# A change to a kernel

A Trainium2 kernel in raw Bass. Each change is traced through the code before it is run; then its result is given, and at the end why.

## The inputs

From the reference program:

~~~python
D_MODEL = 1024
BATCH = 1
SEQ = 256
DEPTH = 2
N_A_LAYERS = DEPTH // 2
N_B_LAYERS = DEPTH - N_A_LAYERS
NORM_EPS = 1e-6
MEM_LEN = 256
MEM_HEADS = 4
MEM_HEAD_DIM = D_MODEL // 8
MEM_WIDTH = MEM_HEADS * MEM_HEAD_DIM
SSD_HEAD_DIM = 64
SSD_INNER = 3 * D_MODEL // 2
SSD_HEADS = SSD_INNER // SSD_HEAD_DIM
SSD_GROUPS = 4
SSD_STATE = 128
CONV_WIDTH = 4
SSD_CHUNK = 128
DT_MIN = 1e-3
DT_MAX = 1e-1
CONV_CH = SSD_INNER + 2 * SSD_GROUPS * SSD_STATE
A_IN_WIDTH = SSD_INNER + CONV_CH + SSD_HEADS + MEM_WIDTH
A_MIX_WIDTH = SSD_INNER + MEM_WIDTH
HEAD_DIM = 64
Q_HEADS = D_MODEL // HEAD_DIM
KV_HEADS = 4
WINDOW = 128
ATTN_BLOCK = 128
ROT_DIM = HEAD_DIM // 4
ROPE_THETA = 500000.0
Q_WIDTH = Q_HEADS * HEAD_DIM
KV_WIDTH = KV_HEADS * HEAD_DIM
B_MIX_WIDTH = Q_WIDTH + MEM_WIDTH
N_EXPERT_GROUPS = 4
EXPERTS_PER_GROUP = 8
N_EXPERTS = N_EXPERT_GROUPS * EXPERTS_PER_GROUP
TOP_K_IN_GROUP = 2
D_EXPERT = D_MODEL // 2
kernel_name = 'yoco_ssd_swa_sink_memory_hmoe'
~~~

## The kernel

This version passes the check below. Parts that the changes do not touch are left out, as marked.

~~~python
from contextlib import ExitStack
import numpy as np
import concourse.bass as bass
from concourse import mybir
F32 = mybir.dt.float32
I32 = mybir.dt.int32
ALU = mybir.AluOpType
ACT = mybir.ActivationFunctionType
X = mybir.AxisListType.X
P = 128
D = 1024
KD = D // P
SEQ = 256
NT = SEQ // P
EPS = 1e-6
SSD_HEADS, SSD_GROUPS, HP = 24, 4, 64
HG = SSD_HEADS // SSD_GROUPS
INNER = SSD_HEADS * HP
GW = INNER // SSD_GROUPS
CONV_CH = INNER + 2 * SSD_GROUPS * P
NCONV = CONV_CH // P
MEM_HEADS = 4
MEM_SCALE = float(P) ** -0.5
Q_HEADS, KV_HEADS, HD, HALF_ROT = 16, 4, 64, 8
ATT_SCALE = float(HD) ** -0.5
NG, EG = 4, 8
# ... lines 27 to 32 stand in the diff
TOKS = 64
NBANK = 8
# ... lines 35 to 47 stand in the diff
    AT[_f] = (_n, _w)
    _n += _w
SMALL = _n
TILES_A, TILES_B = 15, 7
# ... lines 52 to 55 left out
UNITS_OF = units_of()
NU = len(UNITS_OF)
# ... lines 58 to 63 left out
        for half in range(2):
            for what in ("gate", "up"):
                jobs += [("expert", layer, u, what, half, q) for q in range(P // toks)]
        for half in range(2):
            jobs += [("expert", layer, u, "down", half, q) for q in range(P // toks)]
    return jobs
def place_jobs():
    at, uses = {}, [0] * SLOTS
    def put(job, slot):
        uses[slot] += 1
        at[job] = slot, uses[slot]
    free = list(range(OWN))
    for n in range(TILES_A):
        for half in range(2):
# ... lines 78 to 106 left out
def cut(ap, **sizes):
    (name, size), = sizes.items()
    return ap.rearrange(f"p ({name} z) -> p {name} z", **{name: size})
def spread_last(ap, n):
    return ap.rearrange("p (a o) -> p a o", o=1).broadcast_to([ap.shape[0], ap.shape[1], n])
def spread_mid(ap, n):
    return ap.rearrange("p (o a) -> p o a", o=1).broadcast_to([ap.shape[0], n, ap.shape[1]])
class Core:
    def __init__(self, nc, ins, out, ctx):
        self.nc, self.ins, self.out, self.ctx = nc, ins, out, ctx
        self.small = self.sb("small", SMALL)
        self.h = self.sb("h", NT * D)
        self.xs = self.sb("xs", NT * D)
        self.norm_ss = self.sb("norm_ss", 8)
        self.norm_r = self.sb("norm_r", 8)
# ... lines 122 to 128 left out
        self.units_done = self.sem("units_done")
# ... lines 130 to 136 left out
    def sb(self, name, n, ctx=None):
        return (ctx or self.ctx).enter_context(self.nc.sbuf_tensor(name, [P, n], F32))
# ... lines 139 to 141 left out
    def sem(self, name):
        return self.ctx.enter_context(self.nc.semaphore(name))
# ... lines 144 to 149 left out
        for (stage, _), sem in self.of_stage.items():
            if stage in stages:
                eng.sem_clear(sem)
    def f(self, name, a=0, b=None):
        at, w = AT[name]
        return self.small[:, at + a:at + (w if b is None else b)]
# ... lines 156 to 158 left out
    def cols_at(self, n, k):
        return cut(self.slot(("mixer", n, k // 4)), k=4)[:, k % 4, :]
    def rows_at(self, n, j):
        return cut(self.slot(("mixer", n, j // 2)), j=2)[:, j % 2, :]
    def wait_job(self, eng, job):
        slot, nth = JOB_AT[job]
        eng.wait_ge(self.w_loaded[slot], 16 * nth)
    def wait_tile(self, eng, n):
        for half in range(2):
            self.wait_job(eng, ("mixer", n, half))
    def load_job(self, sp, job, src):
        dst = self.slot(job)
        dst = dst.rearrange("p (a b) -> p a b", a=src.shape[1])
        sp.dma_start(dst, src).then_inc(self.w_loaded[JOB_AT[job][0]], 16)
    def source(self, n):
# ... lines 174 to 177 left out
        def rows(w, i):
# ... lines 179 to 199 left out
    def load_mixer_half(self, sp, n, half):
        src = self.source(n)
        size = src.shape[1] // 2
        self.load_job(sp, ("mixer", n, half), src[:, size * half:size * half + size, :])
    def load_mixer_tile(self, sp, n):
        for half in range(2):
            self.load_mixer_half(sp, n, half)
class Units:
    def __init__(self, core, order, freed, holds=None, first=0):
        self.core, self.freed = core, freed
        holds = holds or {}
        units = [key for key in order if key not in holds]
        self.at = {key: core.first_unit + i for i, key in enumerate(units)}
        assert len(self.at) == len(units)
        core.first_unit += len(units)
        held = [key for keys in holds.values() for key in keys]
        free, user, self.of, self.before = [*range(first, NBANK), *range(first)], {}, {}, {}
        for key in order:
            for k in holds.get(key, [key]):
                if k not in self.of:
                    bank = self.of[k] = free.pop(0)
                    self.before[k] = user.get(bank)
                    user[bank] = k
                    if k not in held:
                        free.append(bank)
            if held and key == held[-1]:
                free += [self.of[k] for k in held]
    def bank(self, key):
        return self.core.banks[self.of[key]]
    def wait_free(self, pe, key):
        if self.before[key]:
            pe.wait_ge(*self.freed(*self.before[key]))
    def wait_done(self, eng, key):
        eng.wait_ge(self.core.units_done, self.at[key] + 1)
def transposes(c, pe, out, blocks, last_inc=True):
    for i, block in enumerate(blocks):
        ins = pe.transpose(out[:, i * P:(i + 1) * P], block, c.f("ident"))
# ... lines 237 to 240 left out
        ins = pe.matmul(out[:, t * 256:(t + 1) * 256], cut(qT, h=4)[:, h, t * P:(t + 1) * P], cut(kT, h=4)[:, h, :],
                        start=True, stop=True)
# ... lines 243 to 245 left out
        ins = pe.matmul(out[:, 0:256], cut(v, m=2)[:, m, h * P:(h + 1) * P], cut(pT, m=2)[:, m, :],
                        start=(m == 0), stop=(m == 1))
# ... lines 248 to 255 left out
        ins = pe.matmul(U.bank(("out", q))[:, :], cut(mT, h=4)[:, h, (q // 2) * P:(q // 2) * P + P],
                        c.rows_at(n, h)[:, 512 * (q % 2):512 * (q % 2) + 512], start=(h == 0), stop=False)
    if h == 3:
        ins.then_inc(s["out_tile"], 1)
# ... lines 260 to 263 left out
        for half in halves:
# ... lines 265 to 273 left out
            some(1, m, (0, 1)).then_inc(s["out_tile"], 1)
    some(t, last, (i % 2,)).then_inc(c.units_done, 1)
    if i == 1:
        some(1, n, (0, 1)).then_inc(s["out_tile"], 1)
def project(c, pe, out, lhsT, rhs, n=KD):
    for k in range(n):
        ins = pe.matmul(out, lhsT(k), rhs(k), start=(k == 0), stop=(k == n - 1))
    ins.then_inc(c.units_done, 1)
class Norm:
    def __init__(self, c, src, at, by_act, by_dve, xs=None):
        self.c, self.src, self.by_act, self.by_dve = c, cut(src, t=NT), by_act, by_dve
        self.xs = cut((c.xs if xs is None else xs)[:, :], t=NT)
        self.ss, self.r = ([v[:, at + t:at + t + 1] for t in range(NT)] for v in (c.norm_ss, c.norm_r))
    def warm(self, act):
        act.activation(self.c.norm_r[:, 6:7], self.c.norm_ss[:, 4:5], ACT.Sqrt)
    def act(self, act, t, steps=3):
        act.activation(self.xs[:, t, :], self.src[:, t, :], ACT.Square, accum_out=self.ss[t]).then_inc(self.by_act, 1)
        act.wait_ge(self.by_dve, steps * t + 1)
        act.activation(self.r[t], self.ss[t], ACT.Sqrt).then_inc(self.by_act, 1)
    def dve(self, dve, t):
        dve.wait_ge(self.by_act, 2 * t + 1)
        dve.tensor_scalar(self.ss[t], self.ss[t], 1.0 / D, EPS, ALU.mult, ALU.add).then_inc(self.by_dve, 1)
        dve.wait_ge(self.by_act, 2 * t + 2)
        dve.reciprocal(self.r[t], self.r[t]).then_inc(self.by_dve, 1)
        dve.wait_ge(self.by_dve, 3 * t + 2)
        dve.tensor_scalar(self.xs[:, t, :].rearrange("q (k p) -> q p k", k=KD), self.src[:, t, :].rearrange("q (p k) -> q p k", k=KD),
                          self.r[t], None, ALU.mult).then_inc(self.by_dve, 1)
# ... lines 301 to 303 left out
def norm_T_units(c, pe, out, i, xs=None):
    xs = (c.xs if xs is None else xs)[:, :].rearrange("q (t k p) -> q t k p", t=NT, k=KD)
    transposes(c, pe, out, [xs[:, t, 2 * i + kk, :] for kk in range(2) for t in range(NT)])
class Router:
    UNITS = [("out", 0), ("out", 1), ("x2T", 0), ("x2T", 1), ("out", 2), ("router", 0), ("out", 3), ("x2T", 2), ("x2T", 3),
             ("router", 1), ("places", 0)]
    SEMS = "h_new n2_act n2_dve x2T_act x2T_dve rw_ready rt_dve rt_act counted"
# ... lines 311 to 313 left out
        self.c, self.U, self.s, self.layer, self.xnT = c, U, s, layer, xnT
        self.ss, self.r = ([v[:, 4 + t:5 + t] for t in range(NT)] for v in (c.norm_ss, c.norm_r))
# ... lines 316 to 323 left out
        return cut(self.xnT, k=KD)[:, 4 * (i % 2):4 * (i % 2) + 4, P * (i // 2):P * (i // 2) + P]
    def pool_weights(self, pool):
        c, w = self.c, self.c.f(f"route_w{self.layer}")
        pool.tensor_tensor(cut(w, k=KD), cut(w, k=KD), spread_last(c.f(f"ffn_rows{self.layer}"), NG + NE), ALU.mult).then_inc(self.s["rw_ready"], 1)
    def act(self, act, key):
        c, U, s = self.c, self.U, self.s
        kind, i = key
        if kind == "x2T" and i % 2 == 0:
            t = i // 2
            U.wait_done(act, key)
            act.activation(self.x2T(i), cut(U.bank(key), k=4), ACT.Copy).then_inc(s["x2T_act"], 1)
            act.wait_ge(s["h_new"], 2 * t + 2)
            h, xs = cut(c.h, t=NT)[:, t, :], cut(c.xs[:, :], t=NT)[:, t, :]
            act.activation(xs, h, ACT.Square, accum_out=self.ss[t]).then_inc(s["n2_act"], 1)
            act.wait_ge(s["n2_dve"], 2 * t + 1)
            act.activation(self.r[t], self.ss[t], ACT.Sqrt).then_inc(s["n2_act"], 1)
            act.wait_ge(s["n2_dve"], 2 * t + 2)
            act.activation(xs.rearrange("q (k p) -> q p k", k=KD), h.rearrange("q (p k) -> q p k", k=KD), ACT.Copy,
                           scale=self.r[t]).then_inc(s["n2_act"], 1)
        elif kind == "places":
            act.wait_ge(s["rt_dve"], self.GROUP_LOGITS)
            act.activation(self.ge, self.ge, ACT.Exp).then_inc(s["rt_act"], 1)
            act.wait_ge(s["rt_dve"], self.TOP_TWO)
            act.activation(self.ed, self.dd, ACT.Exp).then_inc(s["rt_act"], 1)
    def pe(self, pe, key):
        c, U, s = self.c, self.U, self.s
        kind, i = key
# ... lines 351 to 373 left out
    def dve(self, dve, key):
        c, U, s = self.c, self.U, self.s
        kind, i = key
        if kind == "out":
            U.wait_done(dve, key)
            hq = c.h[:, 512 * i:512 * i + 512]
            dve.tensor_tensor(hq, hq, U.bank(key)[:, :], ALU.add).then_inc(s["h_new"], 1)
        elif kind == "x2T" and i % 2:
            t = i // 2
            U.wait_done(dve, key)
            dve.tensor_copy(self.x2T(i), cut(U.bank(key), k=4)).then_inc(s["x2T_dve"], 1)
            dve.wait_ge(s["n2_act"], 3 * t + 1)
            dve.tensor_scalar(self.ss[t], self.ss[t], 1.0 / D, EPS, ALU.mult, ALU.add).then_inc(s["n2_dve"], 1)
            dve.wait_ge(s["n2_act"], 3 * t + 2)
            dve.reciprocal(self.r[t], self.r[t]).then_inc(s["n2_dve"], 1)
        elif kind == "router":
            U.wait_done(dve, key)
            dve.wait_ge(s["n2_dve"], 2 * i + 2)
            dve.scalar_tensor_tensor(out=cut(self.lg, t=NT)[:, i, :], in0=U.bank(key)[:, 0:NG + NE], scalar=self.r[i],
                                     in1=c.f(f"route_b{self.layer}"), op0=ALU.mult, op1=ALU.add).then_inc(s["rt_dve"], 1)
            if i == NT - 1:
                self.choose(dve)
    def choose(self, dve):
        c, U, s = self.c, self.U, self.s
        n = [self.LOGITS]
        def step(ins, used_next=True):
            n[0] += 1
            ins.then_inc(s["rt_dve"], 1)
            if used_next:
                dve.wait_ge(s["rt_dve"], n[0])
# ... lines 404 to 408 left out
        index8 = c.f("index8").rearrange("p (a b e) -> p a b e", a=1, b=1).broadcast_to([P, NT, NG, EG])
# ... lines 410 to 412 left out
        step(dve.tensor_reduce(cut(self.m1, t=NT), lg, X, ALU.max), False)
# ... lines 414 to 424 left out
        step(dve.tensor_reduce(cut(self.i_, t=NT), eq, X, ALU.min), False)
# ... lines 426 to 432 left out
        step(dve.scalar_tensor_tensor(out=l2, in0=o1, scalar=NEG, in1=lg, op0=ALU.mult, op1=ALU.add))
        step(dve.tensor_reduce(cut(self.m2, t=NT), l2, X, ALU.max))
        step(dve.tensor_tensor(eq, l2, per_group(self.m2), ALU.is_ge))
        step(dve.tensor_tensor(eq, eq, index8, ALU.mult))
        step(dve.tensor_reduce(cut(self.i_, t=NT), eq, X, ALU.min))
# ... lines 438 to 444 left out
        step(dve.tensor_reduce(self.gs, cut(self.ge, t=NT), X, ALU.add))
# ... lines 446 to 449 left out
        step(dve.tensor_tensor(cut(self.w1, t=NT), cut(self.w1, t=NT), spread_last(self.gs, NG), ALU.mult))
# ... lines 451 to 455 left out
        key = ("places", 0)
# ... lines 457 to 461 left out
def mixer_a(c):
    ctx = ExitStack()
# ... lines 464 to 472 stand in the diff
        xbcT = sb("xbcT", NCONV * SEQ)
        zs, xtok, xdt, xd, bt, memnT, mkT, mv = c.carve_late(NT * INNER, NT * INNER, 2 * GW, 2 * GW, 512, KD * SEQ, 1024, 1024)
        xdt, xd = ([v[:, i * GW:(i + 1) * GW] for i in range(2)] for v in (xdt, xd))
        xnT = sb("xnT", KD * SEQ)
        mem = memnT
        qT = sb("qT", 1024)
        mT = qT
# ... lines 480 to 488 stand in the diff
        dtx, t_, s_, s2, dt, adt = dtb
        ea, eac, toend, acum = sb("ea", 24), sb("eac", 24), sb("toend", 24), sb("acum", 48)
# ... lines 491 to 499 stand in the diff
        for i in range(len(steps) + 1):
            if i < 8:
                order += [("cb", i), ("A", 2 * i), ("A", 2 * i + 1)]
            order += between[i]
            if i >= 1:
                order += [("st", i - 1)] if i <= 4 else [("yo", i - 5)]
                order += [("yd", i - 1)]
# ... lines 507 to 526 stand in the diff
                return c.units_done, U.at["conv", 4 * n + 3] + 1
            if n < 8:
                return c.units_done, U.at["z", 2 * (n - 5) + 1] + 1
            last = {8: ("q", 3), 9: ("mk", 3), 10: ("mv", 1)}
            if n in last:
                return c.units_done, U.at[last[n]] + 1
            if n < 14:
                return s["out_tile"], n - 10
# ... lines 535 to 541 stand in the diff
        late_free = [U.at["yT", 7]] * 4 + [U.at["mk", 3], U.at["pv", 3]]
# ... lines 543 to 556 stand in the diff
                        sp.wait_ge(*tile_used(prev[1]))
                    c.load_mixer_half(sp, n, half)
            for job in expert_jobs(0)[:FIRST_JOBS]:
                prev, slot = before(job), JOB_AT[job][0]
                if prev:
                    sp.wait_ge(*tile_used(prev[1]))
                else:
                    sp.wait_ge(c.units_done, late_free[slot - OWN] + 1)
# ... lines 565 to 573 stand in the diff
                    R.act(act, key)
                    continue
                if key in squares_at:
                    act.wait_ge(c.units_done, U.at["st", 3] + 1)
                    for st in squares_at[key]:
                        act.wait_ge(s["y_dve"], 2 * st + 2 if st < 4 else 8 + 4 * (st - 4) + 4)
                        if st >= 2:
                            act.wait_ge(s["g_act"], st - 1)
                        act.activation(sq[st % 2], cut(zs, t=NT)[:, st // 4, GW * (st % 4):GW * (st % 4) + GW], ACT.Square,
                                       accum_out=gss[:, st:st + 1]).then_inc(s["g_act"], 1)
                if key == ("outm", 1):
                    act.wait_ge(s["g_dve"], 1)
# ... lines 586 to 610 stand in the diff
                    act.activation(cut(zs, t=NT)[:, i % 2, 512 * (i // 2):512 * (i // 2) + 512], bank[:, :], ACT.Silu).then_inc(s["z_ev"], 1)
                elif kind == "xtok":
                    U.wait_done(act, key)
                    act.activation(cut(xtok, t=NT)[:, i // 3, 512 * (i % 3):512 * (i % 3) + 512], bank[:, :], ACT.Copy).then_inc(s["xtok_ev"], 1)
                elif kind == "bt":
                    U.wait_done(act, key)
                    act.activation(bt[:, :], bank[:, :], ACT.Copy).then_inc(s["bt_ev"], 1)
                elif kind == "ac":
                    act.wait_ge(s["ac_dve"], 2)
                    act.activation(eac[:, :], acum[:, 24:48], ACT.Exp).then_inc(s["ac_act"], 1)
                    act.activation(toend[:, :], toend[:, :], ACT.Exp).then_inc(s["ac_act"], 1)
                elif kind == "q":
                    U.wait_done(act, key)
                    act.activation(cut(qT, h=4)[:, i, :], bank[:, 0:256], ACT.Copy).then_inc(s["q_ev"], 1)
# ... lines 625 to 643 left out
                elif kind == "pT":
                    U.wait_done(act, key)
                    act.activation(pTs, bank[:, :], ACT.Copy).then_inc(s["pt_ev"], 1)
                elif kind == "pv":
                    U.wait_done(act, key)
                    act.activation(cut(mT, h=4)[:, i, :], bank[:, 0:256], ACT.Copy).then_inc(s["pv_ev"], 1)
                elif kind == "yT" and i % 2 == 0:
                    U.wait_done(act, key)
                    for b in range(3):
# ... lines 653 to 660 stand in the diff
        @block.gpsimd
        def _(pool):
            n = [0]
            def step(ins):
                n[0] += 1
                ins.then_inc(s["pool_x"], 1)
            pool.wait_ge(ld_small, 16)
            R.pool_weights(pool)
            pool.wait_ge(s["dt_dve"], 17)
            pool.wait_ge(s["ac_act"], 2)
            pool.wait_ge(s["conv_act"], NCONV)
            for st, (ch, gr) in enumerate(steps):
                pool.wait_ge(s["xtok_ev"], 3 * ch + 3)
                if st >= 2:
                    pool.wait_ge(c.units_done, U.at["yd", st - 2] + 1)
                    pool.wait_ge(s["y_dve"], 2 * (st - 2) + 1 if st - 2 < 4 else 8 + 4 * (st - 6) + 3)
# ... lines 677 to 684 left out
                                        spread_last(c.f("d_skip", HG * gr, HG * gr + HG), HP), ALU.mult))
        def pool_done(st, what):
            base = 3 * st if st < 4 else 12 + 2 * (st - 4)
# ... lines 688 to 694 stand in the diff
                    continue
# ... lines 696 to 724 stand in the diff
                    if i % 2 == 0:
                        c.wait_tile(pe, n)
                    x, t = cut(memnT if kind == "mv" else xnT, k=KD), i % 2
                    project(c, pe, out[:, :], lambda k: x[:, k, t * P:(t + 1) * P], lambda k: c.cols_at(n, k))
                elif kind == "xtok":
                    ch, j = i // 3, 4 * (i % 3)
                    pe.wait_ge(s["conv_act"], j + 4)
                    transposes(c, pe, out, [cut(xbcT, j=NCONV)[:, j + q, ch * P:(ch + 1) * P] for q in range(4)])
                elif kind == "bt":
                    pe.wait_ge(s["conv_act"], NCONV)
                    transposes(c, pe, out, [cut(xbcT, j=NCONV)[:, 12 + q, 0:P] for q in range(4)])
                elif kind == "ac":
                    pe.wait_ge(s["dt_dve"], 17)
# ... lines 738 to 755 stand in the diff
                    attend_scores(c, pe, out, qT, mkT, i)
                elif kind == "pT":
                    pe.wait_ge(s["sm_dve"], 2 * i + 2)
                    transposes(c, pe, out, [cut(ex[i % 2], t=NT)[:, t, m * P:(m + 1) * P] for m in range(2) for t in range(NT)])
                elif kind == "pv":
                    pe.wait_ge(s["pt_ev"], i + 1)
                    pe.wait_ge(s["mv_ev"], 2)
                    attend_values(c, pe, out, mv, pTs, i)
                elif kind == "st":
                    pe.wait_ge(s["bt_ev"], 1)
                    pe.wait_ge(s["pool_x"], pool_done(i, "xw"))
                    pe.matmul(out[:, 0:GW], cut(bt, g=4)[:, i, :], xw[i % 2][:, :], start=True, stop=True).then_inc(c.units_done, 1)
                elif kind == "yo":
                    pe.wait_ge(s["st_ev"], i + 1)
                    pe.matmul(out[:, 0:GW], cut(xbcT, j=NCONV)[:, 16 + i, P:2 * P], cut(state, g=4)[:, i, :],
                              start=True, stop=True).then_inc(c.units_done, 1)
# ... lines 772 to 789 left out
        def _(dve):
            def chain(signal, start=0):
                n = [start]
                def step(ins):
                    n[0] += 1
# ... lines 795 to 802 stand in the diff
                dve.tensor_tensor(cut(E[i % 4], h=3), cut(E[i % 4], h=3), spread_mid(cbm[(i // 2) % 2][:, :], 3),
                                  ALU.mult).then_inc(s["m_dve2"], 1)
            for key in order:
# ... lines 806 to 809 left out
                if key == ("outm", 1):
# ... lines 811 to 815 left out
                    for st, (ch, gr) in enumerate(steps):
                        z = cut(zs, t=NT)[:, ch, GW * gr:GW * gr + GW]
# ... lines 818 to 824 stand in the diff
                    dve.wait_ge(ld_small, 16)
                    step(dve.tensor_tensor(cut(dtx, t=NT), cut(bank[:, 0:48], t=NT), spread_mid(c.f("dt_bias"), NT), ALU.add))
# ... lines 827 to 836 left out
                    step(dve.tensor_scalar(dt[:, :], dtx[:, :], 0.0, None, ALU.max))
                    step(dve.scalar_tensor_tensor(out=dt[:, :], in0=t_[:, :], scalar=2.0, in1=dt[:, :], op0=ALU.mult, op1=ALU.add))
# ... lines 839 to 849 stand in the diff
                                                      in1=a[:, back:], op0=ALU.mult, op1=ALU.add))
                elif kind == "ac":
# ... lines 852 to 855 left out
                elif kind == "memT":
                    dve.wait_ge(s["memT_ev"], 2 * i + 2)
                    dve.tensor_tensor(cut(c.memT1[:, :], k=KD)[:, 2 * i:2 * i + 2, :], cut(bank[:, :], k=2), spread_last(c.f("mem_norm1", 2 * i, 2 * i + 2), SEQ),
                                      ALU.mult).then_inc(s["mem1_dve"], 1)
# ... lines 860 to 862 left out
                elif kind == "cb":
                    U.wait_done(dve, key)
# ... lines 865 to 876 stand in the diff
                    else:
                        dve.wait_ge(s["cb_dve"], (i - 1) // 2 + 1)
# ... lines 879 to 881 left out
                elif kind == "sc":
                    U.wait_done(dve, key)
                    step = chain(s["sm_max"], 2 * i)
                    if i >= 2:
                        dve.wait_ge(c.units_done, U.at["pT", i - 2] + 1)
# ... lines 887 to 893 left out
                elif kind == "yd":
                    ch, gr = steps[i]
# ... lines 896 to 914 left out
class Experts:
# ... lines 916 to 925 left out
    def allocate(self, ctx):
        c, layer = self.c, self.layer
        sb = lambda name, n: c.sb(f"e{layer}_{name}", n, ctx)
# ... lines 929 to 944 left out
    def job_source(self, job, quad):
        if job[0] == "mem":
            _, i, half = job
            return self.c.ins["mem_w_kv"][1].rearrange("(p k) c -> p k c", k=KD)[:, 4 * half:4 * half + 4, 512 * i:512 * i + 512]
        _, _, u, what, half, q = job
        return self.weights(quad[UNITS_OF[u][0]] * IN_QUAD + (UNITS_OF[u][1] + q), what, half)
    def released(self, job):
        if job[0] == "mem":
            return self.s["side_done"], 2 * job[1] + 2
        _, layer, u, what, half, _ = job
# ... lines 955 to 965 left out
    def load_over(self, sp, p, n):
        q = n % 2
        if n < 8:
            half, what = n // 4, ("gate", "up")[n // 2 % 2]
            dst, loaded = cut(self.over_tile(n), k=4), self.o[f"gu{half}_loaded"]
        else:
            half, what = (n - 8) // 2, "down"
            dst, loaded = cut(self.over_tile(n), j=2), self.o[f"down{half}_loaded"]
# ... lines 974 to 983 left out
    def block(self):
        c, layer, s, o = self.c, self.layer, self.s, self.o
        jobs = expert_jobs(layer)
        with c.nc.Block() as block:
            @block.sync
            def _(sp):
# ... lines 990 to 1012 left out
            def _(dve):
# ... lines 1014 to 1035 left out
                    def step(ins):
                        n[0] += 1
                        ins.then_inc(s["ordered"], 1)
                        dve.wait_ge(s["ordered"], n[0])
# ... lines 1040 to 1044 left out
                    step(dve.scalar_tensor_tensor(out=key, in0=full, scalar=16.0, in1=c.f("index8"), op0=ALU.mult, op1=ALU.add))
# ... lines 1046 to 1049 left out
                    step(dve.tensor_tensor(cut(hit, r=q), spread_mid(place, q), spread_last(c.f("index8"), q), ALU.is_equal))
                    step(dve.tensor_tensor(cut(hit, r=q), cut(hit, r=q), spread_mid(c.f("index8"), q), ALU.mult))
# ... lines 1052 to 1261 left out
def mixer_b(c):
    names = ("h_whole x_act x_dve xT_ev xk_dve kv_ev kr_dve kT_ev q_ev qr_dve qT_ev qm_ev as_dve as_act "
             "an_dve an_pool aT_ev av_ev sm_max sm_dve sm_act pt_ev pv_ev out_tile " + Router.SEMS)
    s = c.sems("mixer", names)
    with ExitStack() as ctx:
        sb = lambda name, n: c.sb("b_" + name, n, ctx)
        xkT, qT, kd, kT, ee, exs, pTs, rot, aTs, vt = c.carve_late(KD * SEQ, 8 * SEQ, NT * 512, 4 * SEQ, 4 * 512, 1024, 512, GRAN - 1536, 1024, NT * 256)
        ee = [ee[:, 512 * i:512 * i + 512] for i in range(4)]
        xnT, qtok = sb("xnT", KD * SEQ), sb("qtok", NT * 1024)
        attT = qtok
        qmT = sb("qmT", 1024)
        mkT, mv = c.mkT1, c.mv1
# ... lines 1274 to 1282 left out
        order = [("xT", i) for i in range(4)] + [("q", 0), ("q", 1), ("kv", 0), ("kv", 1), ("qT", 0), ("qT", 1), ("qm", 0), ("kT", 0), ("kT", 1)]
# ... lines 1284 to 1295 left out
        holds = {("outm", h): [("out", i) for i in range(4)] for h in range(4)}
# ... lines 1297 to 1303 left out
        U = Units(c, order, freed, holds, first=4)
        R = Router(c, U, s, 1, xnT, sb("work", 512))
        ss, rr = c.norm_ss[:, 0:NT], c.norm_r[:, 0:NT]
# ... lines 1307 to 1311 left out
                return s["out_tile"], n - B0 - 3
# ... lines 1313 to 1484 left out
        def _(dve):
            def chain(signal, start=0):
                n = [start]
                def step(ins):
                    n[0] += 1
                    ins.then_inc(signal, 1)
                    dve.wait_ge(signal, n[0])
                return step
            def turn(step, x, t, heads):
                a, b = cut(rot_c[:, 0:16 * heads], h=heads), cut(rot_s[:, 0:16 * heads], h=heads)
                step(dve.tensor_tensor(a, x[:, :, 0:16], spread_mid(c.f("cos", 16 * t, 16 * t + 16), heads), ALU.mult))
                step(dve.tensor_tensor(b, x[:, :, 0:16], spread_mid(c.f("sin", 16 * t, 16 * t + 16), heads), ALU.mult))
# ... lines 1497 to 1511 left out
            for key in order:
# ... lines 1513 to 1521 left out
                    dve.tensor_tensor(cut(xkT, k=KD)[:, 2 * i:2 * i + 2, :], cut(bank, k=2), spread_last(c.f("kv_norm", 2 * i, 2 * i + 2), SEQ),
                                      ALU.mult).then_inc(s["xk_dve"], 1)
# ... lines 1524 to 1541 left out
                elif kind == "as":
# ... lines 1543 to 1555 left out
                    sinks = c.f("sinks", 4 * kv + odd, 4 * kv + odd + 3)[:, ::2]
# ... lines 1557 to 1571 left out
def final_norm(c):
# ... lines 1573 to 1575 left out
    ss, r = ([v[:, t:t + 1] for t in range(NT)] for v in (c.norm_ss, c.norm_r))
    with c.nc.Block() as block:
        @block.sync
        def _(sp):
# ... lines 1580 to 1585 left out
        def _(act):
# ... lines 1587 to 1593 left out
        def _(dve):
# ... lines 1595 to 1617 left out
def pack_small(v):
    a = np.zeros((P, SMALL), np.float32)
    def put(name, x):
        at, w = AT[name]
        a[:, at:at + w] = x
    def by_row(w):
        return np.asarray(w).reshape(P, -1)
# ... lines 1625 to 1649 left out
    put("conv_b", np.asarray(v["a_conv_b"][0]).reshape(NCONV, P).T)
    put("gnorm", np.asarray(v["a_gnorm_w"][0]).reshape(INNER // P, P).T)
    put("dt_bias", np.asarray(v["a_dt_bias"][0])[None, :])
# ... lines 1653 to 1665 stand in the diff
        aps[name] = nc.dram_tensor(f"in_{name}", a.shape, mybir.dt.from_np(a.dtype), kind="ExternalInput").ap()
    out = nc.dram_tensor("out", (1, SEQ, D), F32, kind="ExternalOutput").ap()
    build(nc, aps, out)
    result = run_bass_kernel_spmd(nc, [{f"in_{name}": a for name, a in arrays.items()}], core_ids=[0])
    return result.results[0]["out"]
~~~

## The check

Each version is built for the chip and then run in the instruction-level simulator with its race detector on. The run must end, and the outputs must be finite and agree with the reference within bounds. A version can fail by a data race, a semaphore race, a deadlock, NaN or inf, wrong values, a read of memory that it has not written, or a refusal by the build. The simulator fills memory that was never written with NaN and refuses most reads of bytes that still belong to an earlier tile.

## Change 1, to the kernel above

~~~diff
--- before.py
+++ after.py
@@ -27,6 +27,7 @@
 NE = NG * EG
 DE = D // 2
 NEG = -1e30
+DT_ROWS = 32
 GRAN = 2048
 OWN, LATE = 11, 6
 SLOTS = OWN + LATE
@@ -35,13 +36,14 @@
 QUADS, IN_QUAD = 8, 4
 WIDE = 4
 OVER_ROUNDS = 4
-FIELDS = [("ident", P), ("tri", P), ("ones", P), ("iota", SEQ), ("band_prev", P), ("band_cur", P),
-          ("index8", EG), ("cos", NT * 16), ("sin", NT * 16),
-          ("a_norm", KD), ("mem_norm0", KD), ("mem_norm1", KD), ("kv_norm", KD), ("b_norm", KD),
-          ("ffn_norm0", KD), ("ffn_norm1", KD), ("ffn_rows0", KD), ("ffn_rows1", KD), ("conv_w", NCONV * 4), ("conv_b", NCONV), ("gnorm", INNER // P),
-          ("dt_bias", SSD_HEADS), ("a_log", SSD_HEADS), ("d_skip", SSD_HEADS), ("sinks", Q_HEADS),
-          ("route_b0", NG + NE), ("route_b1", NG + NE), ("route_w0", KD * (NG + NE)), ("route_w1", KD * (NG + NE)),
-          ("dt_w", KD * SSD_HEADS)]
+FIRST_FIELDS = [("a_norm", KD), ("ones", P), ("conv_w", NCONV * 4), ("conv_b", NCONV), ("dt_w", KD * DT_ROWS), ("dt_sum", SSD_HEADS),
+                ("dt_bias", SSD_HEADS), ("a_log", SSD_HEADS)]
+FIELDS = FIRST_FIELDS + [
+    ("ident", P), ("tri", P), ("iota", SEQ), ("band_prev", P), ("band_cur", P), ("index8", EG), ("cos", NT * 16), ("sin", NT * 16),
+    ("mem_norm0", KD), ("mem_norm1", KD), ("kv_norm", KD), ("b_norm", KD), ("ffn_norm0", KD), ("ffn_norm1", KD), ("ffn_rows0", KD),
+    ("ffn_rows1", KD), ("gnorm", INNER // P), ("d_skip", SSD_HEADS), ("sinks", Q_HEADS),
+    ("route_b0", NG + NE), ("route_b1", NG + NE), ("route_w0", KD * (NG + NE)), ("route_w1", KD * (NG + NE))]
+FIRST_SMALL = sum(w for _, w in FIRST_FIELDS)
 AT = {}
 _n = 0
 for _f, _w in FIELDS:
@@ -464,9 +466,12 @@
     g = c.ins
     names = ("x_act x_dve xT_ev dt_dve dt_act conv_dve conv_act z_ev q_ev m_act m_dve memT_ev mk_ev mv_ev xtok_ev bt_ev "
              "ac_dve ac_act cb_dve seg_dve exp_act m_dve2 pool_x st_ev y_dve sm_max sm_dve sm_act pt_ev pv_ev g_act g_dve yT_act yT_dve "
-             "out_tile mem1_dve " + Router.SEMS)
+             "out_tile mem1_dve xw_ev sq_dve rb_dve rb_act xn_dve dtp_ev acT_ev acum_stored " + Router.SEMS)
     s = c.sems("mixer", names)
-    ld_small = c.sem("ld_small")
+    ld_first, ld_small = c.sem("ld_first"), c.sem("ld_small")
+    ld_xT = [c.sem(f"ld_xT{half}") for half in range(2)]
+    e_loaded = [c.sem(f"e_loaded{i}") for i in range(4)]
+    acum_rows = c.nc.dram_tensor("acum_rows", (NT * SSD_HEADS, P), F32).ap()
     ld_x, ld_mem = ([c.sem(f"ld_{n}{t}") for t in range(NT)] for n in ("x", "mem"))
     with ctx:
         sb = lambda name, n: c.sb("a_" + name, n, ctx)
@@ -480,9 +485,13 @@
         acc = sb("acc", 3 * SEQ)
         E = [c.xs[:, GW * i:GW * i + GW] for i in range(4)]
         yt = c.xs[:, 4 * GW:5 * GW]
-        cbm = [sb(f"cbm{i}", P) for i in range(2)]
+        cbm2 = sb("cbm", 2 * P)
+        cbm = [cbm2[:, P * i:P * i + P] for i in range(2)]
         xw = [acc[:, i * GW:(i + 1) * GW] for i in range(2)]
         sq = xw
+        xT, xTw, rb = c.memT1, c.xs, cbm2
+        squares, raw, dtT = xbcT[:, 8 * SEQ:16 * SEQ], [xbcT[:, (16 + i) * SEQ:(17 + i) * SEQ] for i in range(4)], xbcT[:, 15 * SEQ:16 * SEQ]
+        acT = qT[0:NT * SSD_HEADS, 0:P]
         state, ex, pTs = xbcT[:, 0:4 * GW], [xbcT[:, 4 * GW + 512 * i:4 * GW + 512 * i + 512] for i in range(2)], xbcT[:, 4 * GW + 1024:4 * GW + 1536]
         yT = xbcT[:, 0:12 * SEQ]
         dtb = [sb(f"dt{i}", 2 * SSD_HEADS) for i in range(6)]
@@ -491,9 +500,9 @@
         smc = sb("smc", 64)
         gss = sb("gss", 8)
         steps = [(ch, gr) for ch in range(NT) for gr in range(SSD_GROUPS)]
-        order = [("xT", i) for i in range(4)] + [("dt", 0)]
-        order += [("conv", j) for j in range(NCONV)]
-        order += [("z", 0), ("xtok", 0), ("xtok", 1), ("xtok", 2), ("bt", 0), ("ac", 0), ("z", 1), ("xtok", 3), ("xtok", 4), ("xtok", 5)]
+        order = [("conv", 0), ("conv", 1), ("ss", 0), ("conv", 2), ("conv", 3), ("dtp", 0), ("conv", 4), ("dt", 0)]
+        order += [("conv", j) for j in range(5, NCONV)]
+        order += [("z", 0), ("xtok", 0), ("xtok", 1), ("xtok", 2), ("bt", 0), ("ac", 0), ("acT", 0), ("z", 1), ("xtok", 3), ("xtok", 4), ("xtok", 5)]
         order += [("z", 2)] + [("memT", i) for i in range(4)] + [("z", 3), ("z", 4)]
         between = [[("z", 5)], [("q", 0)], [("q", 1)], [("q", 2), ("q", 3)], [("mk", 0)], [("mv", 0), ("sc", 0)], [("mv", 1), ("pT", 0)],
                    [("mk", 1), ("pv", 0), ("sc", 1)], [("mk", 2), ("pT", 1), ("sc", 2)]]
@@ -507,20 +516,23 @@
         order += [("mk", 3), ("pv", 1), ("pT", 2), ("sc", 3), ("pv", 2), ("outm", 0), ("pT", 3), ("outm", 1), ("pv", 3), ("outm", 2), ("outm", 3)]
         order += [("yT", i) for i in range(8)] + Router.UNITS
         holds = {("outm", h): [("out", i) for i in range(4)] for h in range(4)}
+        def conv_done(i):
+            return 5 * min(i, 4) + 4 * max(i - 4, 0)
         def freed(kind, i):
             if kind in Router.KINDS:
                 return Router.freed(s, kind, i)
             if kind == "yT":
                 return s["yT_dve" if i % 2 else "yT_act"], i // 2 + 1 if i % 2 else 3 * (i // 2) + 3
-            return {"xT": (s["xT_ev"], 2 * i + 2), "dt": (s["dt_dve"], 1), "conv": (s["conv_dve"], 4 * i + 4),
+            return {"ss": (s["rb_dve"], 1), "dtp": (s["dtp_ev"], 1), "dt": (s["dt_dve"], 1), "conv": (s["conv_dve"], conv_done(i + 1)), "acT": (s["acT_ev"], 1),
                     "xtok": (s["xtok_ev"], i + 1), "bt": (s["bt_ev"], 1), "ac": (s["ac_dve"], 2), "z": (s["z_ev"], i + 1),
                     "q": (s["q_ev"], i + 1), "memT": (s["mem1_dve"], i + 1), "mk": (s["mk_ev"], i + 1),
-                    "mv": (s["mv_ev"], i + 1), "cb": (s["cb_dve"], i + 1), "A": (s["seg_dve"], 3 * i + 3),
+                    "mv": (s["mv_ev"], i + 1), "cb": (s["cb_dve"], i + 1),
                     "sc": (s["sm_act"], 2 * i + 2), "pT": (s["pt_ev"], i + 1), "pv": (s["pv_ev"], i + 1),
                     "st": (s["st_ev"], i + 1), "yo": (s["y_dve"], 8 + 4 * i + 1),
                     "yd": (s["y_dve"], 2 * i + 1 if i < 4 else 8 + 4 * (i - 4) + 2),
                     "out": (s["h_new"], i + 1)}[kind]
-        U = Units(c, order, freed, holds)
+        pe_order = [key for key in order if key[0] != "A"]
+        U = Units(c, pe_order, freed, holds)
         R = Router(c, U, s, 0, xnT, acc)
         def tile_used(n):
             if n < 5:
@@ -535,7 +547,6 @@
             return c.units_done, U.at["out", 3] + 1
         def heads(ap, n=HG):
             return cut(ap, h=n)
-        x_norm = Norm(c, c.h, 0, s["x_act"], s["x_dve"])
         mem_norm = Norm(c, mem, 2, s["m_act"], s["m_dve"])
         squares_at = {("yd", 5): [0, 1, 2], ("yd", 6): [3, 4], ("yd", 7): [5], ("outm", 0): [6, 7]}
         experts = Experts(c, 0)
@@ -543,14 +554,19 @@
         block = ctx.enter_context(c.nc.Block())
         @block.sync
         def _(sp):
-            for t in range(NT):
-                sp.dma_start(cut(c.h, t=NT)[:, t, :], g["x"][0, t * P:(t + 1) * P, :]).then_inc(ld_x[t], 16)
-            sp.dma_start(c.small[:, :], g["small"]).then_inc(ld_small, 16)
-            for n in range(2):
+            sp.dma_start(c.small[:, 0:FIRST_SMALL], g["small"][:, 0:FIRST_SMALL]).then_inc(ld_first, 16)
+            for half in range(2):
+                at = slice(4 * half * SEQ, 4 * (half + 1) * SEQ)
+                sp.dma_start(xT[:, at], g["xT"][:, at]).then_inc(ld_xT[half], 16)
+                c.load_mixer_half(sp, 0, half)
+            sp.dma_start(c.small[:, FIRST_SMALL:], g["small"][:, FIRST_SMALL:]).then_inc(ld_small, 16)
+            for n in range(1, 5):
                 c.load_mixer_tile(sp, n)
             for t in range(NT):
                 sp.dma_start(cut(mem, t=NT)[:, t, :], g["mem"][0, t * P:(t + 1) * P, :]).then_inc(ld_mem[t], 16)
-            for n in range(2, TILES_A):
+            for t in range(NT):
+                sp.dma_start(cut(c.h, t=NT)[:, t, :], g["x"][0, t * P:(t + 1) * P, :]).then_inc(ld_x[t], 16)
+            for n in range(5, TILES_A):
                 for half in range(2):
                     prev = before(("mixer", n, half))
                     if prev:
@@ -565,9 +581,17 @@
                 c.load_job(sp, job, experts.job_source(job, [0]))
         @block.scalar
         def _(act):
-            for t in range(NT):
-                act.wait_ge(ld_x[t], 16)
-                x_norm.act(act, t)
+            act.activation(c.norm_r[:, 6:7], c.norm_ss[:, 4:5], ACT.Sqrt)
+            act.wait_ge(ld_first, 16)
+            for k in range(KD):
+                act.wait_ge(ld_xT[k // 4], 16)
+                act.activation(cut(xTw, k=KD)[:, k, :], cut(xT, k=KD)[:, k, :], ACT.Copy, scale=c.f("a_norm", k, k + 1)).then_inc(s["xw_ev"], 1)
+            def load_decays(st):
+                for i in (2 * st, 2 * st + 1):
+                    ch, gr = steps[st]
+                    row = SSD_HEADS * ch + HG * gr + 3 * (i % 2)
+                    rows = acum_rows[row:row + 3, :].rearrange("(o r) l -> o (r l)", o=1)
+                    act.dma_start(E[i % 4][:, :], rows.broadcast_to([P, GW])).then_inc(e_loaded[i % 4], 16)
             for key in order:
                 kind, i = key
                 if kind in ("out",) + Router.KINDS:
@@ -586,25 +610,37 @@
                     act.activation(gss[:, :], gss[:, :], ACT.Sqrt).then_inc(s["g_act"], 1)
                 if kind == "outm":
                     continue
-                bank = U.bank(key)
-                if kind in ("xT", "memT"):
+                bank = U.bank(key) if kind != "A" else None
+                if kind == "ss":
+                    act.wait_ge(s["rb_dve"], 1)
+                    act.activation(rb[:, :], rb[:, :], ACT.Sqrt).then_inc(s["rb_act"], 1)
+                elif kind == "dtp":
+                    U.wait_done(act, key)
+                    act.activation(dtT, bank[:, 0:SEQ], ACT.Copy).then_inc(s["dtp_ev"], 1)
+                    act.wait_ge(ld_small, 16)
+                elif kind == "acT":
+                    U.wait_done(act, key)
+                    act.activation(acT, bank[0:NT * SSD_HEADS, 0:P], ACT.Copy).then_inc(s["acT_ev"], 1)
+                    act.wait_ge(s["acT_ev"], 1)
+                    act.dma_start(acum_rows, acT).then_inc(s["acum_stored"], 16)
+                elif kind == "memT":
                     U.wait_done(act, key)
                     if i == 0:
-                        if kind == "xT":
-                            act.wait_ge(ld_small, 16)
-                        else:
-                            act.wait_ge(s["m_dve"], 6)
-                    dst, w = (xnT, "a_norm") if kind == "xT" else (memnT, "mem_norm0")
+                        act.wait_ge(s["m_dve"], 6)
                     for kk in range(2):
                         k = 2 * i + kk
-                        act.activation(cut(dst, k=KD)[:, k, :], bank[:, kk * 256:(kk + 1) * 256], ACT.Copy,
-                                       scale=c.f(w, k, k + 1)).then_inc(s[kind + "_ev"], 1)
+                        act.activation(cut(memnT, k=KD)[:, k, :], bank[:, kk * 256:(kk + 1) * 256], ACT.Copy,
+                                       scale=c.f("mem_norm0", k, k + 1)).then_inc(s["memT_ev"], 1)
+                    if i == 3:
+                        act.wait_ge(s["acum_stored"], 16)
+                        for st in range(2):
+                            load_decays(st)
                 elif kind == "dt":
                     act.wait_ge(s["dt_dve"], 2)
                     act.activation(t_[:, :], t_[:, :], ACT.Exp, scale=-1.0).then_inc(s["dt_act"], 1)
                     act.activation(ea[:, :], c.f("a_log"), ACT.Exp).then_inc(s["dt_act"], 1)
                 elif kind == "conv":
-                    act.wait_ge(s["conv_dve"], 4 * i + 4)
+                    act.wait_ge(s["conv_dve"], conv_done(i + 1))
                     act.activation(cut(xbcT, j=NCONV)[:, i, :], cut(acc, b=3)[:, i % 3, :], ACT.Silu).then_inc(s["conv_act"], 1)
                 elif kind == "z":
                     U.wait_done(act, key)
@@ -653,8 +689,11 @@
                         j = 3 * (i % 4) + b
                         act.activation(cut(yT, t=NT)[:, i // 4, j * P:(j + 1) * P], bank[:, b * P:(b + 1) * P], ACT.Copy,
                                        scale=c.f("gnorm", j, j + 1)).then_inc(s["yT_act"], 1)
+                elif kind == "yd" and i < 6:
+                    U.wait_done(act, key)
+                    load_decays(i + 2)
                 if key == ("z", 0):
-                    act.wait_ge(c.units_done, U.at["xT", 3] + 1)
+                    act.wait_ge(c.units_done, U.at["conv", 3] + 1)
                     for t in range(NT):
                         act.wait_ge(ld_mem[t], 16)
                         mem_norm.act(act, t)
@@ -688,7 +727,8 @@
             return base + {"xdt": 1, "xw": 2, "xd": 3 if st < 4 else 2}[what]
         @block.tensor
         def _(pe):
-            for key in order:
+            pe.wait_ge(ld_first, 16)
+            for key in pe_order:
                 kind, i = key
                 if kind == "outm":
                     memory_rows(c, pe, U, s, mT, TILES_A - 4, i)
@@ -696,29 +736,42 @@
                 out = U.bank(key)
                 if kind != "out":
                     U.wait_free(pe, key)
-                if kind == "xT":
-                    if i == 0:
-                        pe.wait_ge(ld_small, 16)
-                        pe.wait_ge(s["x_dve"], 6)
-                    norm_T_units(c, pe, out, i)
+                if key == ("conv", 0):
+                    for k in range(KD):
+                        if k % 4 == 0:
+                            c.wait_job(pe, ("mixer", 0, k // 4))
+                        pe.wait_ge(s["xw_ev"], k + 1)
+                        ins = pe.matmul(out[:, 0:256], c.cols_at(0, k)[:, 0:P], cut(xTw, k=KD)[:, k, :], start=(k == 0), stop=(k == KD - 1))
+                    ins.then_inc(c.units_done, 1)
+                elif kind == "ss":
+                    pe.wait_ge(s["sq_dve"], 2)
+                    project(c, pe, out[:, 0:256], lambda k: c.f("ones"), lambda k: cut(squares, k=KD)[:, k, :])
                 elif kind == "memT":
                     if i == 0:
                         pe.wait_ge(s["m_dve"], 6)
+                        pe.wait_ge(ld_small, 16)
                     norm_T_units(c, pe, out, i)
+                elif kind == "dtp":
+                    pe.wait_ge(s["xn_dve"], 2)
+                    for k in range(KD):
+                        q = DT_ROWS * (k % 4)
+                        ins = pe.matmul(out[q:q + DT_ROWS, 0:SEQ], cut(c.f("dt_w"), k=KD)[:, k, :], cut(xnT, k=KD)[:, k, :],
+                                        start=(k < 4), stop=(k >= 4))
+                    ins.then_inc(c.units_done, 1)
                 elif kind == "dt":
-                    pe.wait_ge(s["xT_ev"], 8)
+                    pe.wait_ge(s["dtp_ev"], 1)
                     for t in range(NT):
-                        for k in range(KD):
-                            ins = pe.matmul(out[:, 24 * t:24 * t + 24], cut(xnT, k=KD)[:, k, t * P:(t + 1) * P],
-                                            cut(c.f("dt_w"), k=KD)[:, k, :], start=(k == 0), stop=(k == KD - 1))
+                        ins = pe.matmul(out[:, 24 * t:24 * t + 24], cut(dtT, t=NT)[:, t, :], c.f("dt_sum"), start=True, stop=True)
                     ins.then_inc(c.units_done, 1)
                 elif kind in ("conv", "q", "mk"):
                     n = {"conv": i // 4, "q": 8, "mk": 9}[kind]
                     if i % 4 == 0:
                         c.wait_tile(pe, n)
+                    if key == ("conv", 4):
+                        pe.wait_ge(ld_small, 16)
                     if kind == "mk" and i == 0:
                         pe.wait_ge(s["memT_ev"], 8)
-                    x = cut(memnT if kind == "mk" else xnT, k=KD)
+                    x = cut(memnT if kind == "mk" else xTw if n == 0 else xnT, k=KD)
                     project(c, pe, out[:, 0:256], lambda k: c.cols_at(n, k)[:, P * (i % 4):P * (i % 4) + P], lambda k: x[:, k, :])
                 elif kind in ("z", "mv"):
                     n = 5 + i // 2 if kind == "z" else 10
@@ -738,18 +791,13 @@
                     for ch in range(NT):
                         pe.matmul(out[:, 24 * ch:24 * ch + 24], c.f("tri"), cut(adt, t=NT)[:, ch, :], start=True, stop=True)
                     pe.matmul(out[:, 48:72], c.f("ones"), cut(adt, t=NT)[:, 0, :], start=True, stop=True).then_inc(c.units_done, 1)
+                elif kind == "acT":
+                    pe.matmul(out[0:NT * SSD_HEADS, 0:P], adt[:, :], c.f("tri"), start=True, stop=True).then_inc(c.units_done, 1)
                 elif kind == "cb":
                     ch, gr = steps[i]
                     x = cut(xbcT, j=NCONV)
                     pe.matmul(out[:, 0:P], x[:, 12 + gr, ch * P:(ch + 1) * P], x[:, 16 + gr, ch * P:(ch + 1) * P],
                               start=True, stop=True).then_inc(c.units_done, 1)
-                elif kind == "A":
-                    ch, gr = steps[i // 2]
-                    for hh in range(3):
-                        hd = HG * gr + 3 * (i % 2) + hh
-                        ins = pe.matmul(out[:, hh * P:(hh + 1) * P], cut(adt, t=NT)[:, ch, hd:hd + 1].broadcast_to([P, P]),
-                                        c.f("tri"), start=True, stop=True)
-                    ins.then_inc(c.units_done, 1)
                 elif kind == "sc":
                     pe.wait_ge(s["q_ev"], i + 1)
                     pe.wait_ge(s["mk_ev"], i + 1)
@@ -795,8 +843,22 @@
                     ins.then_inc(signal, 1)
                     dve.wait_ge(signal, n[0])
                 return step
-            for t in range(NT):
-                x_norm.dve(dve, t)
+            for half in range(2):
+                at = slice(4 * half * SEQ, 4 * (half + 1) * SEQ)
+                dve.wait_ge(ld_xT[half], 16)
+                dve.tensor_tensor(squares[:, at], xT[:, at], xT[:, at], ALU.mult).then_inc(s["sq_dve"], 1)
+            dve.wait_ge(ld_first, 16)
+            def norm_x():
+                U.wait_done(dve, ("ss", 0))
+                dve.tensor_scalar(rb[:, :], U.bank(("ss", 0))[:, 0:SEQ], 1.0 / D, EPS, ALU.mult, ALU.add).then_inc(s["rb_dve"], 1)
+                dve.wait_ge(s["rb_act"], 1)
+                dve.reciprocal(rb[:, :], rb[:, :]).then_inc(s["rb_dve"], 1)
+                dve.wait_ge(s["rb_dve"], 2)
+                dve.wait_ge(s["xw_ev"], KD)
+                for half in range(2):
+                    k = slice(4 * half, 4 * half + 4)
+                    dve.tensor_tensor(cut(xnT, k=KD)[:, k, :], cut(xTw[:, :], k=KD)[:, k, :], spread_mid(rb[:, :], 4), ALU.mult).then_inc(s["xn_dve"], 1)
+            norm_x()
             y_step = chain(s["y_dve"])
             def decay_scores(i):
                 dve.wait_ge(s["exp_act"], i + 1)
@@ -818,7 +880,7 @@
                         dve.tensor_scalar(z, z, gss[:, st:st + 1], None, ALU.mult).then_inc(s["g_dve"], 1)
                 if kind == "outm":
                     continue
-                bank = U.bank(key)
+                bank = U.bank(key) if kind != "A" else None
                 if kind == "dt":
                     step = chain(s["dt_dve"])
                     U.wait_done(dve, key)
@@ -839,11 +901,16 @@
                     step(dve.scalar_tensor_tensor(out=cut(adt, t=NT), in0=cut(dt, t=NT), scalar=-1.0, in1=spread_mid(ea[:, :], NT),
                                                   op0=ALU.mult, op1=ALU.mult))
                 elif kind == "conv":
-                    step = chain(s["conv_dve"], 4 * i)
+                    step = chain(s["conv_dve"], conv_done(i))
                     U.wait_done(dve, key)
+                    if i == 4:
+                        dve.wait_ge(ld_small, 16)
                     if i >= 3:
                         dve.wait_ge(s["conv_act"], i - 2)
                     a = cut(acc, b=3)[:, i % 3, :]
+                    if i < 4:
+                        step(dve.tensor_tensor(raw[i], bank[:, 0:SEQ], rb[:, :], ALU.mult))
+                        bank = raw[i]
                     step(dve.tensor_scalar(a, bank[:, 0:SEQ], c.f("conv_w", 4 * i + 3, 4 * i + 4), c.f("conv_b", i, i + 1), ALU.mult, ALU.add))
                     for back in (1, 2, 3):
                         step(dve.scalar_tensor_tensor(out=a[:, back:], in0=bank[:, 0:SEQ - back], scalar=c.f("conv_w", 4 * i + 3 - back, 4 * i + 4 - back),
@@ -865,12 +932,10 @@
                     dve.tensor_tensor(cbm[i % 2][:, :], bank[:, 0:P], c.f("tri"), ALU.mult).then_inc(s["cb_dve"], 1)
                 elif kind == "A":
                     ch, gr = steps[i // 2]
-                    U.wait_done(dve, key)
-                    if i >= 4:
-                        dve.wait_ge(c.units_done, U.at["yd", (i - 4) // 2] + 1)
+                    dve.wait_ge(e_loaded[i % 4], 16 * (i // 4 + 1))
                     for hh in range(3):
                         hd = 24 * ch + HG * gr + 3 * (i % 2) + hh
-                        dve.tensor_scalar(cut(E[i % 4], h=3)[:, hh, :], cut(bank[:, 0:GW], h=3)[:, hh, :], acum[:, hd:hd + 1], 0.0,
+                        dve.tensor_scalar(cut(E[i % 4], h=3)[:, hh, :], cut(E[i % 4], h=3)[:, hh, :], acum[:, hd:hd + 1], 0.0,
                                           ALU.subtract, ALU.min).then_inc(s["seg_dve"], 1)
                     if i == 0:
                         dve.wait_ge(s["cb_dve"], 1)
@@ -1653,13 +1718,17 @@
     put("a_log", np.asarray(v["a_a_log"][0])[None, :])
     put("d_skip", np.asarray(v["a_d_skip"][0])[None, :])
     put("sinks", np.asarray(v["b_sinks"][0])[None, :])
-    put("dt_w", by_row(np.asarray(v["a_in_w"][0])[:, INNER + CONV_CH:INNER + CONV_CH + SSD_HEADS]))
+    dt_w = np.zeros((D, DT_ROWS), np.float32)
+    dt_w[:, 0:SSD_HEADS] = np.asarray(v["a_in_w"][0])[:, INNER + CONV_CH:INNER + CONV_CH + SSD_HEADS]
+    put("dt_w", by_row(dt_w))
+    put("dt_sum", np.tile(np.eye(DT_ROWS)[:, 0:SSD_HEADS], (P // DT_ROWS, 1)))
     return a
 def kernel(**inputs):
     import concourse.bacc as bacc
     from concourse.bass_utils import run_bass_kernel_spmd
     nc = bacc.Bacc("TRN2", target_bir_lowering=False, num_devices=1)
     arrays = {name: np.ascontiguousarray(inputs[name]) for name in INPUTS}
+    arrays["xT"] = np.ascontiguousarray(np.asarray(inputs["x"])[0].T).reshape(P, KD * SEQ)
     arrays["small"] = pack_small({k: np.asarray(x) for k, x in inputs.items()})
     aps = {}
     for name, a in arrays.items():
~~~

### Trace

1. Hunks in order.
 - DT_ROWS and the FIRST_FIELDS/FIELDS split: `small` is reordered, `dt_w` widens to 8*32 and `dt_sum` is new.
 - New semaphores: ld_first, ld_xT, e_loaded, and xw_ev, sq_dve, rb_dve, rb_act, xn_dve, dtp_ev, acT_ev, acum_stored. New DRAM tensor `acum_rows`.
 - Aliases: xT=memT1, xTw=xs, rb=cbm2, squares/raw/dtT in xbcT, acT in qT.
 - Order: xT units go; ss, dtp and acT come in. The `freed` table, `conv_done` and `pe_order` (without A) change.
 - `x_norm` is removed.
 - SP: new load order, with `h` loaded after mem.
 - ACT: a warm-up Sqrt, xTw scaling, `load_decays`, and ss/dtp/acT cases.
 - PE: the x transposes and A matmuls go; ss, dtp, a new dt and acT come in.
 - DVE: squares, `norm_x`, a fifth conv step for i<4, and A working in place on E.
 - Packing: `xT`, padded `dt_w`, `dt_sum`.

2. Layout of xT. `x[0].T` reshaped to (128, 8*256) puts d = 8p+k on partition p, block k. Weights are viewed as "(p k) c" and `a_norm` is per k, so they agree. The squares are of unscaled xT. Multiplying by `ones` [128,128] sums over partitions and repeats the sum on all 128, giving [128,256]. Then `1/D`, EPS, sqrt and reciprocal match RMS norm.

3. Do the aliases in xbcT collide? squares covers blocks 8..15, raw 16..19, dtT 15. PE reads squares for ss; DVE waits for ss, then xn_dve reaches 2, PE runs dtp, and ACT writes dtT. So dtT lands after squares is read. conv 15's output overwrites dtT, but its conv_dve comes after DVE waited on dt's unit. raw[0..3] is read only by conv 0..3 on DVE, each step waiting on its semaphore, long before ACT writes block 16. No overlap remains.

4. conv counts. conv_done gives 5, 10, 15, 20, 24, ..., 96 for i=19. DVE starts at conv_done(i) and makes 1+4 steps for i<4, else 4. ACT and `freed` both use conv_done(i+1), so these agree.

5. Banks, from 0: conv0=0, conv1=1, ss=2, conv2=3, conv3=4, dtp=5, conv4=6, dt=7, conv5=0. conv5 waits conv_dve>=5, which DVE reaches after norm_x. norm_x needs ss, already issued by PE with a fresh bank, and xw_ev 8 from ACT. No cycle at the start.

6. dtp in PSUM: k=0..3 write rows 0, 32, 64, 96 with start; k=4..7 add in the same quadrants. The Trainium skill's PSUM page makes the cleared zone bank × written quadrant, so the four groups do not clear each other. Output is [32,256] from lhsT [128,32]. dt_sum is eye(32)[:, :24] tiled four times, so the dt matmul sums the four partials. Values match.

7. xTw is c.xs. mem_norm writes xs on ACT after conv 3's unit. DVE's last read of xTw is xn_dve 2; PE waited on that for dtp, and ACT waited for dtp. xT in memT1: ACT's reads are covered by DVE's `s["xw_ev"], KD` wait before memT writes it. Both close.

8. Decay rows. acT = adt^T·tri, rows 24*ch+hd, the same sum as the old A. ACT waits acT_ev before storing, and acum_stored 16 before the loads. q's write to qT follows that wait. The row slice of 3*128=384 matches GW.
 - First loads follow memT 3's unit, so xs has been read.
 - i=0..3 need 16. At yd 0, ACT loads i=4,5 into E[0], E[1], and DVE needs 32. At yd 5 it loads i=14,15 and needs 64. Each reload follows the PE read, and no two loads share a semaphore in flight.
 - Could ACT stall at yd(i-1)? A(2i) on DVE runs decay_scores for 2i-1 (`(i - 1) // 2 + 1` is its cb wait), and its row was loaded one round earlier. PE can proceed.

9. ld_small: fields moved late include tri, ident, gnorm, mem_norm and index8. PE waits at conv 4 and memT, ACT at dtp, DVE at conv 4, Pool at its start. a_norm, conv_w, conv_b, dt_w, a_log, dt_bias are in the first part. Covered.

10. ACT's first instruction: `act.activation(c.norm_r[:, 6:7], c.norm_ss[:, 4:5], ACT.Sqrt)`. Who has written norm_ss column 4? In printed code only Router.ss does, much later. Lines 122 to 128 and 130 to 136 of Core are left out, so an initialisation there cannot be seen. This stays open as a possible unwritten read.

11. The removed block took `act.wait_ge(ld_x[t], 16)` with x_norm. Who reads c.h now? SP writes it: `sp.dma_start(cut(c.h, t=NT)[:, t, :], ...).then_inc(ld_x[t], 16)`. The first reader is Router.dve for ("out", 0): `U.wait_done(dve, key)`, then `dve.tensor_tensor(hq, hq, U.bank(key)[:, :], ALU.add)`. Does any printed line wait on ld_x? The new ACT prologue waits for ld_first and ld_xT; the z 0 branch waits for ld_mem; DVE waits for ld_xT, ld_first and ld_small; PE waits on ld_first and ld_small. None names ld_x.
 Formerly ACT's Square waited on ld_x, and x_act led on to DVE and PE, so every later use of h was ordered. No added line puts that edge back. DVE's left-out lines 806 to 809 are unchanged text, and the old code needed no wait there.

12. Can another edge cover it? Weight tiles 5 and later are issued after h on the same SP queue, and PE waits for them. The DMA page of the Trainium skill says completion is not FIFO per issuing engine, and tells the author to wait on the DMA's own semaphore. Its strongly ordered increment might make a later 16-engine load imply this one landed, but that is a side effect of the spread over engines, not an edge from ld_x. So the write of h by DMA and DVE's read and write of h stand unordered by any semaphore. In time the load lands early, so values would probably be right; a race detector still sees the pair.

13. Weighing: layouts, counts, banks and decay reloads hold. Two things stand out. The missing ld_x wait is visible in the printed lines and does not depend on schedule. The warm-up read of norm_ss column 4 depends on unseen lines. The forecast is a data race on c.h between its load and the residual add, with an unwritten read at the warm-up as the second possibility.

Verdict before the run: it fails with a data race (chance of passing: 22 in 100).

### Result

The version read memory that it had not written, or went out of bounds.

~~~text
RuntimeError: Attempt to read data for sbuf tensor norm_ss (id: 9) accessed memory that's uninitialized
~~~

## Trying a fix

Step 10 names this read: `norm_ss` in the message is the tensor whose column 4 the added warm-up `Sqrt` reads. A memset on DVE, counted on the idle `x_dve`, must precede it. Step 11's missing `ld_x` wait is mended too, before the residual adds.

~~~diff
--- before.py
+++ after.py
@@ -582,4 +582,5 @@
         @block.scalar
         def _(act):
+            act.wait_ge(s["x_dve"], 1)
             act.activation(c.norm_r[:, 6:7], c.norm_ss[:, 4:5], ACT.Sqrt)
             act.wait_ge(ld_first, 16)
@@ -844,4 +845,5 @@
                     dve.wait_ge(signal, n[0])
                 return step
+            dve.memset(c.norm_ss[:, 4:5], 0.0).then_inc(s["x_dve"], 1)
             for half in range(2):
                 at = slice(4 * half * SEQ, 4 * (half + 1) * SEQ)
@@ -882,4 +884,7 @@
                     continue
                 bank = U.bank(key) if kind != "A" else None
+                if key == ("yd", 7):
+                    for t in range(NT):
+                        dve.wait_ge(ld_x[t], 16)
                 if kind == "dt":
                     step = chain(s["dt_dve"])
~~~

The memset waits for nothing, so the warm-up reads zero and cannot deadlock. The two `ld_x` waits come before DVE touches `c.h`, and those loads are issued without any wait, so they also end. `x_dve` has no other printed use left in this mixer. The first run stopped at ACT's first instruction, so faults in the long aliasing chain may still be hidden; that is the main risk. Chance of passing: 66 in 100.

The patched version deadlocked.

~~~text
DeadlockException: Deadlock detected!
simulate(): machine quiescent with 46 timeline(s) still parked — deadlock:
  core 0 I-1323: parked on SemWait { wait: SyncWait { sync_type: semaphore, id: 159, ant_name: Some("mixer_rb_act"), wait_mode: sem_ge_imm, wait_value: Some(1), wait_reg: None }, receive_overhead_ns: 7 }
  core 0 I-1325: parked on DeviceAcquire { device: Engine { engine: DVE, component: WAIT_STAGE }, role: OTHER, parts: DeviceParts { mask: 65535, mode: 0 } }
  core 0 I-165: parked on SemWait { wait: SyncWait { sync_type: semaphore, id: 125, ant_name: Some("mixer_conv_dve"), wait_mode: sem_ge_imm, wait_value: Some(5), wait_reg: None }, receive_overhead_ns: 8 }
  core 0 I-167: parked on DeviceAcquire { device: Engine { engine: Activation, component: WAIT_STAGE }, role: OTHER, parts: DeviceParts { mask: 65535, mode: 0 } }
[cut]
~~~

### A second try, on top of the first

The first fault is gone: both engines run past the warm-up, and a deadlock it hid now shows. The message, cut after four timelines, has one instruction waiting for `mixer_rb_act` to reach 1 and Activation's for `mixer_conv_dve` to reach 5. DVE runs `norm_x()` before its key loop and waits there for the `Sqrt` on `rb`. ACT issues that `Sqrt` only at key `("ss", 0)`, third in `order`. At `("conv", 0)` it first waits for `conv_done(1)` = 5, steps that DVE makes only after `norm_x()`. Each waits for the other; the change's `order` with `norm_x()` ahead of the loop closes this cycle. Trace step 5 checked PE's side only. The `Sqrt` has to precede ACT's conv waits, so it moves ahead of the loop, after the eight scalings. Reordering the units would shift banks and counts.

~~~diff
--- before.py
+++ after.py
@@ -588,4 +588,6 @@
                 act.wait_ge(ld_xT[k // 4], 16)
                 act.activation(cut(xTw, k=KD)[:, k, :], cut(xT, k=KD)[:, k, :], ACT.Copy, scale=c.f("a_norm", k, k + 1)).then_inc(s["xw_ev"], 1)
+            act.wait_ge(s["rb_dve"], 1)
+            act.activation(rb[:, :], rb[:, :], ACT.Sqrt).then_inc(s["rb_act"], 1)
             def load_decays(st):
                 for i in (2 * st, 2 * st + 1):
@@ -614,6 +616,5 @@
                 bank = U.bank(key) if kind != "A" else None
                 if kind == "ss":
-                    act.wait_ge(s["rb_dve"], 1)
-                    act.activation(rb[:, :], rb[:, :], ACT.Sqrt).then_inc(s["rb_act"], 1)
+                    pass
                 elif kind == "dtp":
                     U.wait_done(act, key)
~~~

PE reaches `ss` on fresh banks after two conv units that need only loads and `xw_ev`, so `rb_dve` reaches 1 while ACT waits, and DVE then goes on to conv. The `Sqrt` still runs once and no count moves. The later waits for `dtp`, `dt` and the decay reloads at `yd` follow the order of the units on paper. A race or wait in the left-out lines, unreached so far, remains the risk. Chance of passing: 70 in 100.

The patched version passed the check.

The patched version passes; it was not run on a chip. The pass confirms that moving the `Sqrt` cures the deadlock; the memset gives the warm-up a written byte and changes no output. No run tested the `ld_x` waits alone, and they probably order more than is needed. Try 2 says that step 5 checked "PE's side only": it also followed DVE into `norm_x` and took `xw_ev` 8 from ACT.

## Why change 1 failed

The first rule comes from the check: a version can fail by a read of memory that it has not written, and the simulator refused this one. Before the change, the printed lines of this block held no such warm-up. The first printed writer of that byte is the Router's `accum_out=self.ss[t]` (`v[:, 4 + t:5 + t]`), near the end of the block.

On a chip this read alone would be harmless. Its result goes to column 6 of `norm_r`, while the printed users take columns 0 to 5. Only the checker objects.

The second fault falls under the rule that an engine issues in program order: a wait placed ahead of the instruction which, through another engine, makes its count never ends. Before the change `x_norm` ran ahead of the loop on both engines. What DVE's first conv steps needed from ACT's key loop, such as the `xT` evacuations that PE awaited through `xT_ev`, came at keys ahead of ACT's conv waits. That cycle holds on every schedule and would hang a chip too.

The trace in hindsight. Step 10 found the fatal read, but left it open for a possible initialisation in unseen lines, and step 13 ranked it second. The printed first writer and ACT's first place in the block were enough to rank it first.

Step 5's "No cycle at the start" is false. It never followed ACT's key order. Setting `act.wait_ge(s["conv_dve"], conv_done(i + 1))` beside `dve.wait_ge(s["rb_act"], 1)` shows the cycle. Step 4 also miscounts: `conv_done(20)` is 5 * 4 + 4 * 16 = 84, not 96. Its conclusion that the counts agree still holds.

Steps 11 to 13 forecast a race on `c.h`. No run reported one, but the first two stopped early and the patched version waits on `ld_x`, so the runs do not settle it. Step 12 dismissed the other edge too fast. The Trainium skill's DMA page says a semaphore increment lands after every earlier write from that SDMA engine, and a 128-partition load uses 16. PE waits for tile 5, loaded after `h`, before the `out` units. That likely orders the data without a wait on `ld_x`; the source shapes of the weight tiles are left out.

To carry over. When an instruction is added or moved, find a writer ordered ahead of it for each byte it reads. When one engine waits for a step of another, walk both engines in issue order, and check that nothing ahead of that step needs what comes after the wait.
